# A change to a kernel

A Trainium2 kernel in Tile. Each change is traced through the code before it is run; then its result is given, and at the end why.

## The inputs

From the reference program:

~~~python
D_MODEL = 1024
BATCH = 1
SEQ = 1024
DEPTH = 2
DEC_BATCH = 8
DEC_SEQ = 16
PAST_LEN = 512
CHUNK = 64
Q_BLOCK = 128
N_MEM = 256
MLA_HEADS = 4
MLA_NOPE = 128
MLA_ROPE = 64
MLA_V = 128
MLA_Q_RANK = 384
MLA_KV_RANK = 256
MLA_WIDTH = MLA_HEADS * MLA_V
FOX_HEADS = 4
FOX_DIM = 64
FOX_WIDTH = FOX_HEADS * FOX_DIM
MEM_HEADS = 4
MEM_DIM = 64
MEM_WIDTH = MEM_HEADS * MEM_DIM
D_MIX = MLA_WIDTH + FOX_WIDTH + MEM_WIDTH
ROPE_THETA = 10000.0
NORM_EPS = 1e-6
NEG_INF = -1e30
MLA_SCALE = (MLA_NOPE + MLA_ROPE) ** -0.5
FOX_SCALE = FOX_DIM ** -0.5
MEM_SCALE = MEM_DIM ** -0.5
DEEPNORM_ALPHA = (2 * DEPTH) ** 0.25
DEEPNORM_BETA = (8 * DEPTH) ** -0.25
IN_SPLITS = (MLA_Q_RANK, MLA_KV_RANK, MLA_ROPE, MLA_WIDTH,
             FOX_WIDTH, FOX_WIDTH, FOX_WIDTH, FOX_HEADS, FOX_WIDTH,
             MEM_WIDTH, MEM_WIDTH)
D_IN = sum(IN_SPLITS)
kernel_name = 'hybrid_mla_fox_mem_streaming_step'
_drawn_inputs = setup_inputs
def setup_inputs(seed: int = 0) -> dict:
    key = jax.random.key(seed)
    ks = jax.random.split(key, 24)
    f32 = jnp.float32
    nrm = lambda k, shape: jax.random.normal(k, shape, dtype=f32)
    return {
        'x_prompt': nrm(ks[0], (BATCH, SEQ, D_MODEL)),
        'x_sample': nrm(ks[1], (DEC_BATCH, DEC_SEQ, D_MODEL)),
        'cache_mla_latent': nrm(ks[2], (DEPTH, DEC_BATCH, PAST_LEN, MLA_KV_RANK)),
        'cache_mla_krope': nrm(ks[3], (DEPTH, DEC_BATCH, PAST_LEN, MLA_ROPE)),
        'cache_fox_k': nrm(ks[4], (DEPTH, DEC_BATCH, PAST_LEN, FOX_HEADS, FOX_DIM)),
        'cache_fox_v': nrm(ks[5], (DEPTH, DEC_BATCH, PAST_LEN, FOX_HEADS, FOX_DIM)),
        'cache_fox_logf': jax.nn.log_sigmoid(3.0 + nrm(ks[6], (DEPTH, DEC_BATCH, PAST_LEN, FOX_HEADS))),
        'cache_mem_k': nrm(ks[7], (DEPTH, DEC_BATCH, N_MEM, MEM_HEADS, MEM_DIM)),
        'cache_mem_v': nrm(ks[8], (DEPTH, DEC_BATCH, N_MEM, MEM_HEADS, MEM_DIM)),
        'mem_prompt': nrm(ks[9], (BATCH, N_MEM, D_MODEL)),
        'w_in': nrm(ks[10], (DEPTH, D_MODEL, D_IN)) * D_MODEL ** -0.5,
        'b_fox_f': 3.0 + 0.5 * nrm(ks[11], (DEPTH, FOX_HEADS)),
        'mla_q_norm': 1.0 + 0.01 * nrm(ks[12], (DEPTH, MLA_Q_RANK)),
        'mla_kv_norm': 1.0 + 0.01 * nrm(ks[13], (DEPTH, MLA_KV_RANK)),
        'w_uq': nrm(ks[14], (DEPTH, MLA_Q_RANK, MLA_HEADS * (MLA_NOPE + MLA_ROPE))) * MLA_Q_RANK ** -0.5,
        'w_ukv': nrm(ks[15], (DEPTH, MLA_KV_RANK, MLA_HEADS * (MLA_NOPE + MLA_V))) * MLA_KV_RANK ** -0.5,
        'w_mem_kv': nrm(ks[16], (DEPTH, D_MODEL, 2 * MEM_WIDTH)) * D_MODEL ** -0.5,
        'w_out': nrm(ks[17], (DEPTH, D_MIX, D_MODEL)) * (D_MIX ** -0.5 * DEEPNORM_BETA),
        'ln_g': 1.0 + 0.01 * nrm(ks[18], (DEPTH, D_MODEL)),
        'ln_b': 0.01 * nrm(ks[19], (DEPTH, D_MODEL)),
    }
def setup_inputs(seed=0):
    import zlib
    import numpy as np
    out = dict(_drawn_inputs(seed))
    spreads = {}
    factors = {'cache_mla_latent': 3.771,
     'cache_mla_krope': 7.307,
     'cache_fox_k': 2.768,
     'cache_fox_logf': 8.0,
     'cache_mem_k': 4.762,
     'cache_mem_v': 3.72,
     'mla_q_norm': 8.0,
     'mla_kv_norm': 5.693,
     'w_uq': 2.893,
     'ln_g': 4.092,
     'ln_b': 4.099}
    for name, (base, spread) in spreads.items():
        noise = np.random.default_rng([zlib.crc32(name.encode()), seed]).standard_normal(out[name].shape)
        drawn = base * np.exp(spread * noise) if base else spread * noise
        out[name] = __import__('jax').numpy.asarray(drawn.astype(out[name].dtype))
    for name, factor in factors.items():
        out[name] = (out[name] * factor).astype(out[name].dtype)
    return out
~~~

## The kernel

This version passes the check below. Parts that the changes do not touch are left out, as marked.

~~~python
from contextlib import ExitStack
import numpy as np
import concourse.bass as bass
import concourse.tile as tile
from concourse import mybir
from concourse._compat import with_exitstack
F32 = mybir.dt.float32
F32R = mybir.dt.float32r
AF = mybir.ActivationFunctionType
ALU = mybir.AluOpType
AX = mybir.AxisListType.X
P = 128
D = 1024
L = 2
NT = 8
NB = 8
TS = 16
PAST = 512
NMEM = 256
RQ = 384
RKV = 256
EPS = 1e-6
MLA_SCALE = float((128 + 64) ** -0.5)
S64 = 0.125
ALPHA = float((2 * L) ** 0.25)
BIG = 1e30
C_Q, C_KV, C_KR, C_GM = 0, 384, 640, 704
C_FQ, C_FK, C_FV, C_FL, C_GF = 1216, 1472, 1728, 1984, 1988
C_MQ, C_GE = 2244, 2500
EARLY, LRW = 612, 306
U_SLOTS = 25
W_SLOTS = 9
EM = (4,6,8)
PD = 1
X_SLOTS = 10
P_SLOTS = 5
T_SLOTS = 2
ETAIL = 2
NXD = 2
PER = 4
PERF = 1
BGF = True
PERL = 2
PERQ = 2
PERT = 8
GE0 = 4
ZPER = 1
ST_BUFS = 4
XST_BUFS = 4
G_BUFS = 2
TH_BUFS = 3
SPR_BUFS = 3
QV_BUFS = 2
LAGM = 1
LAGF = 1
LAGA = 1
KVF = True
MEMBG = False
PERM = 1
QLN = 1
QLR = 4
PERR = 0
GTF = 0
WM0 = 2
WG1 = 1
WMQ = 2
QPO = True
RPOOL = (1, 3, 5, 7)
PRE = 9
JF = (2,3,1,0)
JA = (0,2,1,3)
TURN = (3,7)
class Enc:
    def __init__(self, tc, ctx, ins, outs):
# ... lines 75 to 78 left out
        pool = lambda name, bufs, **kw: ctx.enter_context(tc.tile_pool(name=name, bufs=bufs, **kw))
        self.cst = pool("cst", 1)
        self.up = pool("up", U_SLOTS)
        self.wp = pool("wp", W_SLOTS)
        self.xp = pool("xp", X_SLOTS)
        self.sp = pool("sp", 2)
        self.dr = pool("dr", 1, space=bass.MemoryType.DRAM)
        self.ps_s = pool("ps_s", 3, space=bass.MemoryType.PSUM)
# ... lines 87 to 94 left out
    def nm(self, s):
        self.n += 1
        return f"{s}_{self.n}"
    def u(self, shape, dt=F32, name="u"):
        return self.up.tile(shape, dt, tag="u", name=self.nm(name))
    def w(self, shape, dt=F32, name="w"):
        return self.wp.tile(shape, dt, tag="w", name=self.nm(name))
    def x(self, shape, dt=F32, name="x"):
        return self.xp.tile(shape, dt, tag="x", name=self.nm(name))
    def pw(self, shape, dt=F32, name="pw"):
        return self.sp.tile(shape, dt, tag="pw", bufs=P_SLOTS, name=self.nm(name))
    def ptw(self):
        return self.sp.tile([P, 2, 512], F32R, tag="ptw", bufs=T_SLOTS, name=self.nm("ptw"))
    def st(self, shape, dt=F32, name="st"):
        return self.sp.tile(shape, dt, tag="st", bufs=ST_BUFS, name=self.nm(name))
    def xst(self, shape, dt=F32, name="xst"):
        return self.sp.tile(shape, dt, tag="xst", bufs=XST_BUFS, name=self.nm(name))
    def g(self, shape, dt=F32, name="g"):
        return self.sp.tile(shape, dt, tag="g", bufs=G_BUFS, name=self.nm(name))
    def th(self, shape, dt=F32, name="th"):
        return self.sp.tile(shape, dt, tag="th", bufs=TH_BUFS, name=self.nm(name))
    def col(self, w=1, name="col"):
        return self.sp.tile([P, w], F32, tag=f"col{w}", bufs=4, name=self.nm(name))
    def xcol(self, w=1, name="xcol"):
        return self.sp.tile([P, w], F32, tag=f"xcol{w}", bufs=4, name=self.nm(name))
    def pss(self):
        return self.ps_s.tile([P, 512], F32, tag="s", name=self.nm("pss"))
    def pst(self):
        return self.ps_t.tile([P, 512], F32, tag="t", name=self.nm("pst"))
    def pso(self):
        return self.ps_o.tile([P, 256], F32, tag="o", name=self.nm("pso"))
    def psx(self):
        return self.ps_x.tile([P, 512], F32, tag="x", name=self.nm("psx"))
    def psj(self):
        return self.psw()[:, 0:256]
    def psw(self):
        return self.pss() if self.bg else self.psx()
    def load(self, dst, src):
        self.nc.sync.dma_start(dst, src)
    def store(self, dst, src):
        self.nc.sync.dma_start(dst, src)
    def f(self, ap):
        return ap.bitcast(F32)
    def split(self, hi, lo, ps, scale=None):
        nc = self.nc
        if scale is None:
            nc.scalar.copy(hi, ps)
            nc.vector.tensor_tensor(lo, ps, self.f(hi), op=ALU.subtract)
        else:
            nc.scalar.activation(hi, ps, AF.Copy if isinstance(scale, float) else AF.Identity, scale=scale)
            nc.vector.scalar_tensor_tensor(lo, ps, scale, self.f(hi), op0=ALU.mult, op1=ALU.subtract)
    def wsplit(self, hi, lo, raw):
        self.nc.scalar.copy(hi, raw)
        self.wn += 1
        dve = self.wdve if self.wdve < 2 else self.wn % 2
        (self.nc.vector if dve else self.nc.gpsimd).tensor_tensor(lo, raw, self.f(hi), op=ALU.subtract)
    def mm3(self, ps, pairs, first=True, last=True):
        n = len(pairs)
        for x, ((ah, al), (bh, bl)) in enumerate(pairs):
            self.nc.tensor.matmul(ps, ah, bh, start=first and x == 0, stop=False)
            self.nc.tensor.matmul(ps, ah, bl, start=False, stop=False)
            self.nc.tensor.matmul(ps, al, bh, start=False, stop=last and x == n - 1)
    def mm(self, ps, lhsT, rhs, start=True, stop=True):
        self.nc.tensor.matmul(ps, lhsT, rhs, start=start, stop=stop)
    def tr(self, out, in_):
        k = in_.shape[0]
        self.nc.tensor.transpose(out, in_, self.ident[:k, :k])
    def consts(self):
        nc, i = self.nc, self.i
        c = lambda shape, name: self.cst.tile(shape, F32, name=name)
        self.ident = c([P, P], "ident")
        self.load(self.ident, i["k_ident"])
        self.tri = c([P, P], "tri")
        self.ones = c([P, P], "ones")
        nc.gpsimd.memset(self.ones, 1.0)
        self.mhalf = c([P, 1], "mhalf")
        nc.gpsimd.memset(self.mhalf, -0.5)
        self.cos = c([P, 9, 32], "cos")
        self.sin = c([P, 9, 32], "sin")
    def late_consts(self):
        self.load(self.tri, self.i["k_tri"])
        self.load(self.cos, self.i["k_cos"])
        self.load(self.sin, self.i["k_sin"])
    def xpair(self, tiles, banks=None):
        out = []
        for kh in range(2):
            hi = self.u([P, 4, 256], F32R, "xh")
            lo = self.u([P, 4, 256], F32R, "xl")
            for kk in range(2):
                ps = (banks or [self.pst])[kk % len(banks or "1")]()
                v = ps.rearrange("p (k t) -> p k t", k=2)
                for a in range(2):
                    for b in range(2):
                        k = kh * 4 + kk * 2 + a
                        self.tr(v[:, a, b * P:(b + 1) * P], tiles[b][:, k * P:(k + 1) * P])
                self.split(hi[:, kk * 2:kk * 2 + 2, :], lo[:, kk * 2:kk * 2 + 2, :], v)
            out.append((hi, lo))
        return out
    def xsample(self, t):
        hi = self.u([P, 8, P], F32R, "xsh")
        lo = self.u([P, 8, P], F32R, "xsl")
        for kk in range(2):
            ps = self.pst()
            v = ps.rearrange("p (k t) -> p k t", k=4)
            for a in range(4):
                k = kk * 4 + a
                self.tr(v[:, a, :], t[:, k * P:(k + 1) * P])
            self.split(hi[:, kk * 4:kk * 4 + 4, :], lo[:, kk * 4:kk * 4 + 4, :], v)
        return hi, lo
    def xtok(self, X, i, k):
        if i == 8:
            return tuple(t[:, k, :] for t in X[4])
        return tuple(t[:, k % 4, (i % 2) * P:(i % 2 + 1) * P] for t in X[i // 2][k // 4])
    def wprep(self, src, parts):
        out = []
        n = sum(p[1] for p in parts)
        kn = 4 if n > P else 8
        for k0 in range(0, 8, kn):
            shape = [P, kn, n if n <= P or n > 256 else 256]
            raw = self.w(shape, name="raw")
            d0 = 0
            for c0, wd in parts:
                self.load(raw[:, :, d0:d0 + wd],
                          src[k0 * P:(k0 + kn) * P, c0:c0 + wd].rearrange("(k p) n -> p k n", p=P))
                d0 += wd
            hi = self.w(shape, F32R, "wh")
            lo = self.w(shape, F32R, "wl")
            self.wsplit(hi[:, :, :n], lo[:, :, :n], raw[:, :, :n])
            out += [(hi[:, k], lo[:, k]) for k in range(kn)]
        return out
    def tokproj(self, ps, X, i, W, n):
        self.mm3(ps[:, :n], [(self.xtok(X, i, k), tuple(t[:, :n] for t in W[k])) for k in range(8)])
    def featproj(self, ps, X, j, W, f):
        self.mm3(ps, [(tuple(t[:, f * P:(f + 1) * P] for t in W[k]),
                       tuple(t[:, k % 4, :] for t in X[j][k // 4])) for k in range(8)])
    def mem_prep(self, l):
        nc = self.nc
        M = []
        tiles = []
# ... lines 234 to 237 left out
        M = []
        for k in range(4):
            hi, lo = self.x([P, 2, 256], F32R, "mxh"), self.x([P, 2, 256], F32R, "mxl")
            v = (self.pss if k % 2 else self.pst)().rearrange("p (k t) -> p k t", k=2)
            for a in range(2):
                for b in range(2):
                    self.tr(v[:, a, b * P:(b + 1) * P], tiles[b][:, (2 * k + a) * P:(2 * k + a + 1) * P])
            self.split(hi, lo, v)
            M.append((hi, lo))
        yield
        def proj(ps, t, W):
            self.mm3(ps, [(tuple(m[:, k % 2, t * P:(t + 1) * P] for m in M[k // 2]), W[k])
                          for k in range(8)])
        KH = [self.x([P, 2, 256], F32R, "mkh") for _ in range(2)]
        KL = self.x([P, 2, 256], F32R, "mkl")
        V = [self.x([P, 4, P], F32R, "mv") for _ in range(2)]
        W = self.wprep(self.i["w_mem_kv"][l], [(0, 256)])
        for t in range(2):
            ps = self.psj()
            proj(ps, t, W)
            s = self.sp.tile([P, 4, 2, 64], F32, tag="spr", bufs=SPR_BUFS, name=self.nm("kd"))
            nc.scalar.copy(s, ps.rearrange("p (h d) -> p h d", h=4).unsqueeze(2).broadcast_to([P, 4, 2, 64]))
            self.store(self.o["p_mem_k"][l, 0, t * P:(t + 1) * P], s[:, :, 0, :])
            pt = self.pst()
            v = pt.rearrange("p (h t) -> p h t", h=4)
            for h in range(4):
                self.tr(v[:, h, :], s[:, h].rearrange("p a d -> p (a d)"))
            kc = slice(t * P, (t + 1) * P)
            for e in range(2):
                r = slice(e * 64, e * 64 + 64)
                nc.scalar.copy(KH[e][:, :, kc], v[:, e::2, :])
                nc.vector.tensor_tensor(KL[r, :, kc], v[r, e::2, :], self.f(KH[e][r, :, kc]), op=ALU.subtract)
        yield
        W = self.wprep(self.i["w_mem_kv"][l], [(256, 256)])
        for t in range(2):
            ps = self.psj()
            proj(ps, t, W)
            s = self.st([P, 256])
            nc.scalar.copy(s, ps)
            self.store(self.o["p_mem_v"][l, 0, t * P:(t + 1) * P], s.rearrange("p (h d) -> p h d", h=4))
            v = s.rearrange("p (h d) -> p h d", h=4)
            nc.vector.tensor_copy(V[t][:, :, 0:64], v)
            nc.gpsimd.tensor_tensor(V[t][:, :, 64:128], v, self.f(V[t][:, :, 0:64]), op=ALU.subtract)
        self.mkv = KH, KL, V
        yield
    def qproj(self, X, W, f, q, scale):
        nc = self.nc
        for j in range(4):
            ps = self.psj()
            self.featproj(ps, X, j, W, f)
            c = slice(j * 256, (j + 1) * 256)
            for e in range(2):
                a, b = slice(e * 64, e * 64 + 64), slice(64 - e * 64, 128 - e * 64)
                nc.scalar.activation(q[e][a, c], ps[a, :], AF.Copy, scale=scale)
                nc.vector.scalar_tensor_tensor(q[e][b, c], ps[a, :], scale, self.f(q[e][a, c]), op0=ALU.mult, op1=ALU.subtract)
    def gates(self, l, X, c0, chunks, more=None):
        nc = self.nc
        W = self.wprep(self.i["w_in"][l], [(c0, 256)])
        for j in range(4):
# ... lines 297 to 306 left out
            for f in range(2):
# ... lines 308 to 321 left out
                yield
    def gate(self, c, j, r=slice(0, P)):
        g = self.g([P, 256])
        self.load(g[r], self.gd[c][r, j * 256:(j + 1) * 256])
        return g
    def norm(self, p, sm, col):
        rs = col()
        self.nc.vector.reciprocal(rs, sm)
        self.nc.gpsimd.tensor_scalar(p, p, rs, 1.0, op0=ALU.mult, op1=ALU.mult)
    def xsoft(self, pss, p, n):
        self.soft(pss, p, n, self.xcol, [(0, 512), (512, 640)] if n == 640 else None)
    def cuts(self, n):
        m = n if n <= 512 else (512 if n != 640 else 320)
        return [(0, m)] + ([(m, n)] if m < n else [])
    def soft(self, pss, p, n, col=None, cut=None):
# ... lines 337 to 341 left out
        for x, (a, b) in enumerate(cut):
            nc.vector.tensor_reduce(nmx[:, x:x + 1], pss[x][:, :b - a], axis=AX, op=ALU.max, negate=True)
        if two:
            nc.vector.tensor_tensor(nmx[:, 0:1], nmx[:, 0:1], nmx[:, 1:2], op=ALU.min)
# ... lines 346 to 350 left out
    def soft_bias(self, pss, p, n, col=None):
        nc = self.nc
        col = col or self.col
        nmx, sm = col(2), col()
        cut = [(0, min(n, 512))] + ([(512, n)] if len(pss) == 2 else [])
        for x, (a, b) in enumerate(cut):
            nc.vector.tensor_tensor_reduce(out=p[:, a:b], in0=pss[x][:, :b - a], in1=p[:, a:b], op0=ALU.add, op1=ALU.min, scale=1.0,
                                           scalar=nmx[:, 0:1] if x else 3.0e38, accum_out=nmx[:, x:x + 1])
        nc.scalar.activation(p[:, :n], p[:, :n], AF.Exp, bias=nmx[:, len(cut) - 1:len(cut)], scale=-1.0, accum_out=sm)
        self.norm(p[:, :n], sm, col)
    def pv(self, Ps, nks, mmf):
# ... lines 362 to 364 left out
        for g in range(0, nkb, 2):
# ... lines 366 to 368 left out
            for kb in order[g:g + 2]:
# ... lines 370 to 373 left out
                if both > 1:
                    pieces.append((kb, slice(c, c + w), slice(qs[0] * P, 256), kb == 0, kb == order[-1]))
                else:
                    pieces += [(kb, slice(c + (x - qs[0]) * P, c + (x - qs[0] + 1) * P), slice(x * P, (x + 1) * P),
                                kb == 0, kb == nks[x] - 1) for x in qs]
                c += w
            pt = self.ptw()
            self.split(pt[:, 0, :c], pt[:, 1, :c], ps[:, :c])
            for kb, cs, qc, first, last in pieces:
                mmf(pt, cs, kb, qc, first, last)
    def pv64(self, po, v, pt, cs, qc, first, last, thin):
        h, l = pt[:, 0, cs], pt[:, 1, cs]
        if thin:
            self.mm(po[0:64, qc], v[:, 0:64], h, first, False)
            self.mm(po[0:64, qc], v[:, 64:128], h, False, False)
            self.mm(po[0:64, qc], v[:, 0:64], l, False, last)
        elif first:
            self.mm(po[:, qc], v, h, True, False)
            self.mm(po[0:64, qc], v[:, 0:64], l, False, False)
        else:
            self.mm(po[0:64, qc], v[:, 0:64], l, False, False)
            self.mm(po[:, qc], v, h, False, last)
    def o64(self, ps, c, e, j, thin=False):
        nc = self.nc
        r = slice(e * 64, e * 64 + 64)
        g = self.gate(c, j, r)
        t = self.th([P, 256])
        if thin:
            nc.vector.tensor_tensor(t[r], ps[0:64, :], g[r], op=ALU.mult)
        else:
            nc.scalar.copy(t[64:128, :], ps[64:128, :])
            nc.vector.tensor_tensor(t[0:64, :], ps[0:64, :], t[64:128, :], op=ALU.add)
            nc.vector.tensor_tensor(t[r], t[0:64, :], g[r], op=ALU.mult)
        self.store(self.md[j][r, c, :], t[r])
    def mem_attn(self, q, KV, h):
        nc = self.nc
        KH, KL, V = KV
        e = h % 2
        r = slice(e * 64, e * 64 + 64)
        for j in range(4):
            ps = self.pss()
            pr = self.pw([P, 2, 256], name="pm")
            nmx, sm = self.col(2), self.col(2)
            for x in range(2):
                tk = slice((2 * j + x) * P, (2 * j + x + 1) * P)
                s = ps[:, x * 256:(x + 1) * 256]
                self.mm(s, q[:, tk], KH[e][:, h // 2, :], True, False)
                self.mm(s, q[r, tk], KL[r, h // 2, :], False, True)
            nc.vector.tensor_reduce(nmx, ps.rearrange("p (x k) -> p x k", x=2), axis=AX, op=ALU.max, negate=True)
            for x in range(2):
                nc.scalar.activation(pr[:, x, :], ps[:, x * 256:(x + 1) * 256], AF.Exp, bias=nmx[:, x:x + 1], accum_out=sm[:, x:x + 1])
            rs = self.col(2)
            nc.vector.reciprocal(rs, sm)
            for x in range(2):
                nc.gpsimd.tensor_scalar(pr[:, x, :], pr[:, x, :], rs[:, x:x + 1], 1.0, op0=ALU.mult, op1=ALU.mult)
            def later(j=j, pr=pr):
                po = self.pso()
                def f(pt, cs, kb, qc, first, last):
                    self.pv64(po, V[kb][:, h, :], pt, cs, qc, first, last, False)
                self.pv([pr[:, 0, :], pr[:, 1, :]], (2, 2), f)
                self.o64(po, 6 + h // 2, e, j)
            yield later
    def fox_kv(self, l, X, p):
        nc = self.nc
        more = [(EARLY + 46, 46)] if p else [(C_FL, 4), (EARLY, 46)]
        W = self.wprep(self.i["w_in"][l], [(C_FK + p * P, P), (C_FV + p * P, P)] + more)
        wide = 302 if p else 306
        if p == 0:
            self.early = self.u([P, 9, 96], name="early")
        KH = [self.u([P, 2, 512], F32R, "fkh") for _ in range(2)]
        KL = [self.x([P, 512], F32R, "fkl") for _ in range(2)]
        V = [self.x([P, 2, 2, P], F32R, "fv") for _ in range(4)]
        pt = None
        for i in range(9):
            ps = self.psw()
            self.tokproj(ps, X, i, W, wide)
            nc.scalar.copy(self.early[:, i, p * 50:p * 50 + wide - 256], ps[:, 256:wide])
            kd = self.sp.tile([P, 2, 2, 64], F32, tag="spr", bufs=SPR_BUFS, name=self.nm("kd"))
            pk = ps[:, 0:P].rearrange("p (h d) -> p h d", h=2)
            pv = ps[:, P:256].rearrange("p (h d) -> p h d", h=2)
# ... lines 454 to 469 left out
            v = V[i // 2][:, i % 2]
            nc.vector.tensor_copy(v[:, :, 0:64], s)
            nc.gpsimd.tensor_tensor(v[:, :, 64:128], s, self.f(v[:, :, 0:64]), op=ALU.subtract)
            if i % 2 == 0:
                pt = self.pst()
            pv2 = pt.rearrange("p (h t) -> p h t", h=2)
            for e in range(2):
                self.tr(pv2[:, e, (i % 2) * P:(i % 2 + 1) * P], kd[:, e].rearrange("p a d -> p (a d)"))
            if i % 2 == 1:
                kh = KH[i // 4]
                kc = slice((i // 2 % 2) * 256, (i // 2 % 2) * 256 + 256)
                nc.scalar.copy(kh[:, :, kc], pv2)
                for e in range(2):
                    r = slice(e * 64, e * 64 + 64)
                    nc.vector.tensor_tensor(KL[i // 4][r, kc], pv2[r, e, :], self.f(kh[r, e, kc]), op=ALU.subtract)
            yield
        self.fkv = KH, KL, V
    def fox_attn(self, q, KV, h, ckb, ncq):
        nc = self.nc
        KH, KL, V = KV
        e = h % 2
        r = slice(e * 64, e * 64 + 64)
        for j in JF:
            pr = []
            for x in range(2):
                i = 2 * j + x
                n = (i + 1) * P
                tk = slice(i * P, (i + 1) * P)
                p = self.pw([P, D], name="pf")
                nc.gpsimd.tensor_scalar(p[:, :n], ckb[:, :n], 1.0, ncq[:, h, i:i + 1], op0=ALU.mult, op1=ALU.add)
                nc.gpsimd.affine_select(p[:, n - P:n], p[:, n - P:n], pattern=[[-1, P]], compare_op=ALU.is_ge,
                                        fill=BIG, base=0, channel_multiplier=1)
                pss = []
                for a in range(0, n, 512):
                    b = min(n, a + 512)
                    ps = self.pss()
                    self.mm(ps[:, :b - a], q[:, tk], KH[a // 512][:, e, 0:b - a], True, False)
                    self.mm(ps[:, :b - a], q[r, tk], KL[a // 512][r, 0:b - a], False, True)
                    pss.append(ps)
                self.soft_bias(pss, p, n)
                pr.append(p)
            def later(j=j, pr=pr):
                po = self.pso()
                def f(pt, cs, kb, qc, first, last):
                    self.pv64(po, V[kb // 2][:, kb % 2, e, :], pt, cs, qc, first, last, j == 0)
                self.pv(pr, (2 * j + 1, 2 * j + 2), f)
                self.o64(po, 4 + h // 2, e, j, j == 0)
            yield later
    def forget(self, l):
        nc = self.nc
        bf = self.sp.tile([P, 4], F32, tag="bf", bufs=1, name=self.nm("bf"))
# ... lines 521 to 533 left out
        nc.vector.scalar_tensor_tensor(t, t, 2.0, uu, op0=ALU.add, op1=ALU.mult)
        nc.vector.scalar_tensor_tensor(x, x, 0.0, t, op0=ALU.min, op1=ALU.subtract)
        self.store(self.o["p_logf"][l, 0].rearrange("(i p) h -> p i h", p=P), x[:, 0:8, :])
        self.store(self.o["s_logf"][l].rearrange("b t h -> (b t) h"), x[:, 8, :])
# ... lines 538 to 542 left out
        ps = self.psj()
        v = ps[:, 0:32].rearrange("p (i h) -> p i h", i=8)
        self.mm(v, self.tri, x[:, 0:8, :], True, False)
        self.mm(v, self.ones, ex, False, True)
        cum = self.sp.tile([P, 4, 8], F32, tag="cum", bufs=1, name=self.nm("cum"))
        ncq = self.sp.tile([P, 4, 8], F32, tag="ncq", bufs=1, name=self.nm("ncq"))
# ... lines 549 to 557 left out
    def ckb(self, h):
        t = self.u([P, D], name="ckb")
        self.load(t, self.ckd[h:h + 1, :].partition_broadcast(P))
        return t
    def rope(self, dst, src, i, nh, eng):
        c = self.cos[:, i, :].unsqueeze(1).broadcast_to([P, nh, 32])
        s = self.sin[:, i, :].unsqueeze(1).broadcast_to([P, nh, 32])
        t = [self.sp.tile([P, 4, 32], F32, tag="th", bufs=TH_BUFS, name=self.nm("rt"))[:, :nh, :] for _ in range(2)]
        x1, x2 = src[:, :, 0:32], src[:, :, 32:64]
        eng.tensor_tensor(t[0], x2, s, op=ALU.mult)
        eng.tensor_tensor(t[1], x2, c, op=ALU.mult)
        eng.tensor_tensor(dst[:, :, 0:32], x1, c, op=ALU.mult)
        eng.tensor_tensor(dst[:, :, 32:64], x1, s, op=ALU.mult)
        eng.tensor_tensor(dst[:, :, 0:32], dst[:, :, 0:32], t[0], op=ALU.subtract)
        eng.tensor_tensor(dst[:, :, 32:64], dst[:, :, 32:64], t[1], op=ALU.add)
    def rstd(self, ss, n):
        self.nc.gpsimd.tensor_scalar(ss, ss, 1.0 / n, EPS, op0=ALU.mult, op1=ALU.add)
        self.nc.gpsimd.tensor_tensor(ss, ss, self.mhalf, op=ALU.pow)
    def lowrank(self, l, X):
        nc = self.nc
        o = self.o
        H = [self.u([P, 2, 512], name="h") for _ in range(5)]
# ... lines 580 to 583 left out
        HY = self.u([P, 8, P], name="hy")
# ... lines 585 to 588 left out
        W = self.wprep(self.i["w_in"][l], [(0, LRW)])
# ... lines 590 to 594 left out
        W = self.wprep(self.i["w_in"][l], [(LRW, LRW)])
        qg = self.sp.tile([P, 3], F32, tag="qg", bufs=1, name=self.nm("qg"))
# ... lines 597 to 623 left out
        def turn(src, tl):
            pt = self.pst()
            for a, i in enumerate(tl):
                self.tr(pt[:, a * P:(a + 1) * P], src(i))
            return pt
        cq = lambda c: lambda i: H[i // 2][:, i % 2, c * P:(c + 1) * P]
        krs = lambda i: kr[:, i].rearrange("p a d -> p (a d)")
        CQ, LT = [], []
        for n, i in enumerate(order):
# ... lines 633 to 649 left out
            if g == 0:
                CQ += [(self.u([P, D], F32R, "cqh"), self.u([P, D], F32R, "cql")) for _ in range(3)]
                LT += [(self.u([P, D], F32R, "lth"), self.u([P, D], F32R, "ltl")) for _ in range(2)]
                KRH = self.u([P, D], F32R, "krh")
                KRL = self.u([P, D], F32R, "krl")
            if g == 1:
                self.wq0 = self.wmla("w_uq", l, 0, 3)
            tl = range(g * 4, g * 4 + 4)
            cs = slice(g * 512, g * 512 + 512)
            for c in range(3):
                self.split(CQ[c][0][:, cs], CQ[c][1][:, cs], turn(cq(c), tl), scale=qg[:, c:c + 1])
            for c in range(2):
                lt = (lambda i: H[i // 2][:, i % 2, RQ:512]) if c == 0 else lambda i: HY[:, i, :]
                self.split(LT[c][0][:, cs], LT[c][1][:, cs], turn(lt, tl))
            self.split(KRH[:, cs], KRL[:, cs], turn(krs, tl))
            for a in range(2):
                self.store(o["p_lat"][l, 0, g * 512 + a * 256:g * 512 + a * 256 + 256, 0:P].rearrange("(a p) r -> p a r", p=P),
# ... lines 667 to 671 left out
    def wrope(self, l, t):
        wq = self.i["w_uq"][l].rearrange("(k p) (h c) -> p k h c", p=P, h=4)
        tv = t.rearrange("p k (h c) -> p k h c", h=4)
        for k in range(3):
            self.load(tv[:, k], wq[:, k, :, 128:192])
    def qrope(self, l, CQ):
# ... lines 678 to 683 left out
        QR = [self.u([P, D], F32R, "qr") for _ in range(4)]
        pt = None
        for i in range(8):
# ... lines 687 to 694 left out
            if i % 2 == 1:
                c = slice((i // 2) * 256, (i // 2 + 1) * 256)
                for h in range(4):
                    e, g = h % 2, h // 2
                    a, b = slice(e * 64, e * 64 + 64), slice(64 - e * 64, 128 - e * 64)
                    self.split(QR[h][a, c], QR[h][b, c], v[a, g, :], scale=MLA_SCALE)
                yield
        self.qr = QR
    def qturn(self, ps, i, alloc):
        s = alloc([P, 4, 64], name="qs")
        self.nc.scalar.copy(s, ps.rearrange("p (h c) -> p h c", h=4))
        q = alloc([P, 4, 64], name="qrt")
        self.rope(q, s, i, 4, self.nc.gpsimd if i in RPOOL else self.nc.vector)
        return q
    def s_qrope(self, l, dst):
        w = self.w([P, 3, 256], name="wr")
        self.wrope(l, w)
        ps = self.psj()
# ... lines 713 to 718 left out
        Q = self.pw([64, 4, 2, 64], name="qrs")
# ... lines 720 to 723 left out
    def qput(self, q, h, src, scale=1.0):
        self.nc.scalar.activation(q[:, :, :, h * TS:(h + 1) * TS], src.rearrange("p (a b t) -> p a b t", b=2, t=TS), AF.Copy, scale=scale)
    def qlat(self, l, dst):
        nc = self.nc
        QL = self.pw([P, 2, 4, 2, 64], name="ql")
# ... lines 729 to 752 left out
    def mla_v(self, l, LT, p):
# ... lines 754 to 760 left out
        V = [(self.u([P, 4, 2, P], F32R, "vh"), self.u([P, 4, 2, P], F32R, "vl")) for _ in range(2)]
        for i in range(8):
            ps = self.psj()
            self.mm3(ps, [(tuple(t[:, i * P:(i + 1) * P] for t in LT[c]), (wt[:, 0, c, :], wt[:, 1, c, :])) for c in range(2)])
            self.split(V[i // 4][0][:, i % 4], V[i // 4][1][:, i % 4], ps.rearrange("p (h d) -> p h d", h=2))
        return V
    def wmla(self, src, l, h, k):
        w = self.i[src][l].rearrange("(k p) (h c) -> p k h c", p=P, h=4)
        raw = self.w([P, k, P], name="raw")
        self.load(raw, w[:, :, h, 0:P])
        wt = self.w([P, 2, k, P], F32R, "wqk")
        self.wsplit(wt[:, 0], wt[:, 1], raw)
        return wt
    def mla_x(self, src, l, X, h, alloc, scale=None, wt=None):
        k = len(X)
        wt = self.wmla(src, l, h, k) if wt is None else wt
        T = (alloc([P, D], F32R, "xnh"), alloc([P, D], F32R, "xnl"))
        for c in (slice(0, 512), slice(512, D)):
            ps = self.psw()
            self.mm3(ps, [((wt[:, 0, x, :], wt[:, 1, x, :]), tuple(t[:, c] for t in X[x])) for x in range(k)])
            self.split(T[0][:, c], T[1][:, c], ps, scale=scale)
        return T
    def mla_attn(self, Q, K, QR, KR, V, h):
        nc = self.nc
        e = h % 2
        r = slice(e * 64, e * 64 + 64)
        for j in JA:
            pr = []
            for x in range(2):
                i = 2 * j + x
                n = (i + 1) * P
                tk = slice(i * P, (i + 1) * P)
                pss = []
                for a, b in self.cuts(n):
                    ps = self.pss()
                    s = ps[:, :b - a]
                    self.mm(s, Q[0][:, tk], K[0][:, a:b], True, False)
                    self.mm(s, Q[0][:, tk], K[1][:, a:b], False, False)
                    self.mm(s, Q[1][:, tk], K[0][:, a:b], False, False)
                    self.mm(s, QR[:, tk], KR[0][:, a:b], False, False)
                    self.mm(s, QR[r, tk], KR[1][r, a:b], False, True)
                    if b == n:
                        nc.vector.memset(ps[0:64, n - a - 64:n - a], -BIG)
                    pss.append(ps)
                p = self.pw([P, D], name="pa")
                self.soft(pss, p, n)
                pr.append(p)
            def later(j=j, pr=pr):
                po = self.pso()
                def f(pt, cs, kb, qc, first, last):
                    vh, vl = (t[:, kb % 4, e, :] for t in V[kb // 4])
                    self.mm(po[:, qc], vh, pt[:, 0, cs], first, False)
                    self.mm(po[:, qc], vh, pt[:, 1, cs], False, False)
                    self.mm(po[:, qc], vl, pt[:, 0, cs], False, last)
                self.pv(pr, (2 * j + 1, 2 * j + 2), f)
                g = self.gate(h, j)
                nc.vector.tensor_tensor(g, po, g, op=ALU.mult)
                self.store(self.md[j][:, h, :], g)
            yield later
    def spr(self, dt=F32):
        return self.sp.tile([P, 640], dt, tag="spr", bufs=SPR_BUFS, name=self.nm("spr"))
    def mask(self, kind, p):
        t = self.xst([P, P], name="msk")
        self.load(t, self.i["k_msk"][:, kind, p, :])
        return t
    def s_keys(self, src, x):
        raw = self.x([P, 2, 256], name="kraw")
        self.load(raw, src.rearrange("(a p) d -> p a d", p=P))
        pt = self.psx()
        v = pt.rearrange("p (c t) -> p c t", c=2)
        for c in range(2):
            for a in range(2):
                self.tr(v[:, c, a * P:(a + 1) * P], raw[:, a, c * P:(c + 1) * P])
        kt = self.x([P, 2, 256], name="kT")
        (self.nc.scalar.copy if x else self.nc.vector.tensor_copy)(kt, v)
        return kt
    def s_vals(self, src):
        raw = self.x([P, 2, 256], name="vraw")
        self.load(raw, src.rearrange("(a p) d -> p a d", p=P))
        return raw
    def s_q(self, kind, n, p):
        t = self.sp.tile([P, 3, P], F32, tag="qv", bufs=QV_BUFS, name=self.nm("qv"))
        self.load(t[:, :2], self.qd[kind][:, :2, p])
        if n == 3:
            self.load(t[0:64, 2], self.qd[kind][0:64, 2, p])
            self.load(t[64:128, 2, 64:128], self.qd[kind][0:64, 2, p, 64:128])
        return t
    def s_row(self, b, c):
        return slice(b * 64 + c * 32, b * 64 + c * 32 + 32)
    def s_scores_heads(self, ps, q, K):
        for a in range(len(K[0])):
            for b in range(2):
                for c in range(2):
                    r = self.s_row(b, c)
                    self.mm(ps[r, a * 256:(a + 1) * 256], q[:, c, r], K[b][a][:, c, :])
    def s_scores_heads_new(self, o, q, new):
        for b in range(2):
            for c in range(2):
                r = self.s_row(b, c)
                self.mm(o[r, :], q[:, c, r], new[:, c * P:(c + 1) * P])
    def s_scores(self, ps, q, K, kr):
        for a in range(len(K[0])):
            cols = slice(a * 256, (a + 1) * 256)
            for c in range(3):
                for b in range(2):
                    r = slice(b * 64, b * 64 + 64)
                    if c < 2:
                        self.mm(ps[r, cols], q[:, c, r], K[b][a][:, c, :], c == 0, False)
                    else:
                        self.mm(ps[r, cols], q[r, 2, r], kr[r, cols], False, True)
    def s_scores_new(self, o, q, new, kr):
        for c in range(2):
            self.mm(o, q[:, c, :], new[:, c * P:(c + 1) * P], c == 0, False)
        self.mm(o, q[0:64, 2, :], kr, False, True)
    def s_pv(self, p, nk, src, new, heads):
        nkb = 2 * nk + (new is not None)
# ... lines 877 to 883 left out
        V = [[self.s_vals(src(b, a)) for a in range(nk)] for b in range(2)]
        yield
        po = self.psx()[:, 0:P if heads else 256]
        for kb in range(nkb):
            first, last = kb == 0, kb == nkb - 1
            for b in range(2):
# ... lines 890 to 894 left out
                else:
                    r = slice(b * 64, b * 64 + 64)
                    self.mm(po[r, :], ph[:, kb * P + b * 64:kb * P + b * 64 + 64], v, first, last)
        yield
# ... lines 899 to 905 left out
    def s_query(self, s, c, dst, scale):
        pt = self.pst()
        self.tr(pt[:, 0:P], s)
        bd = self.x([P, 4, 2, 64], name="bd")
        self.nc.gpsimd.memset(bd, 0.0)
        for e in range(2):
            r = slice(e * 64, e * 64 + 64)
            self.qput(bd[r], 2 * c + e, pt[r, 0:P], scale)
        self.store(dst[:, c], bd.rearrange("p a b r -> p a (b r)"))
    def s_diag(self, pt, ot, p):
        for c in range(2):
            for e in range(2):
                r = slice(e * 64, e * 64 + 64)
                src = pt[r, 0:P].rearrange("p (b h t) -> p b h t", b=2, h=4)[:, :, 2 * c + e, :]
                dst = ot[r, c, p * 32:(p + 1) * 32].rearrange("p (b t) -> p b t", b=2)
                (self.nc.vector.tensor_copy if e else self.nc.scalar.copy)(dst, src)
    def s_mem(self, l):
        kv = lambda n, b, a: self.i[n][l, b].rearrange("t h d -> t (h d)")
        self.sx = self.sp.tile([P, 3, 256], F32, tag="sx", bufs=1, name=self.nm("sx"))
        ot = self.sx[:, 0, :].rearrange("p (c t) -> p c t", c=2)
        for p in range(4):
            K = []
# ... lines 928 to 931 left out
            def scores(p=p, K=K, q=q):
                pr = self.spr()
                ps = self.psx()
                self.s_scores_heads(ps, q, K)
                self.xsoft([ps], pr, 256)
                yield
                for pt in self.s_pv(pr, 1, lambda b, a: kv("cache_mem_v", 2 * p + b, a), None, True):
                    yield
                self.s_diag(pt, ot, p)
            yield scores
    def s_cum(self, l):
# ... lines 943 to 952 left out
        ps = self.pss()
        pn = self.pss()
        v = lambda t: t.rearrange("p b h -> p (b h)")
        for k in range(4):
            o = ps[0:32, k * P:(k + 1) * P]
            self.mm(o, v(lc[:, k]), self.tri, True, k == 0)
            if k:
                self.mm(o, v(ex[:, k - 1]), self.ones, False, True)
        o = pn[0:32, 0:TS]
        self.mm(o, v(ln), self.tri[0:TS, 0:TS], True, False)
        self.mm(o, v(ex[:, 3]), self.ones[:, 0:TS], False, True)
        s = self.spr()
# ... lines 965 to 967 left out
    def s_foxnew(self, s, p):
        pt = self.pst()
        self.tr(pt[:, 0:P], s)
        new = self.st([P, P], name="fnew")
        self.nc.scalar.copy(new, pt[:, 0:P])
        self.store(self.fnd[:, p * P:(p + 1) * P], new)
    def s_fox(self, l):
        nc = self.nc
        cq = self.sp.tile([P, 4], F32, tag="scq", bufs=1, name=self.nm("scq"))
# ... lines 977 to 983 left out
        for p in range(4):
            K = []
# ... lines 986 to 1012 left out
    def s_mla(self, l):
        nc = self.nc
        A = self.sx
        OL = self.u([P, 2, 4, P], name="ol")
        lat = lambda b, a: self.i["cache_mla_latent"][l, b, a * 256:(a + 1) * 256]
        for p in range(4):
            K = []
# ... lines 1020 to 1025 left out
            KR = self.x([P, 512], name="krs")
# ... lines 1027 to 1032 left out
            q = self.s_q(2, 3, p)
            def scores(p=p, K=K, KR=KR, q=q):
                pr = self.spr()
                pss = [self.psx(), self.psx()]
# ... lines 1037 to 1049 left out
    def s_mla_out(self, l):
        nc = self.nc
        OL = self.ol
# ... lines 1053 to 1065 left out
        def units():
            yield from self.s_mem(l)
            yield "flush"
            while self.stage < 1:
                yield
            self.nc.gpsimd.tensor_copy(self.otf[:, 2:4], self.sx[:, 0, :].rearrange("p (c t) -> p c t", c=2))
            yield from self.s_fox(l)
            while self.stage < 2:
                yield
            yield from self.s_mla(l)
# ... lines 1076 to 1090 left out
    def wout(self, l):
        WO = []
        for e in range(8):
            raw = self.w([P, D], name="raw")
            self.load(raw, self.i["w_out"][l, e * P:(e + 1) * P, :])
            hi = self.u([P, D], F32R, "woh")
            lo = self.u([P, D], F32R, "wol")
            self.wsplit(hi, lo, raw)
            WO.append((hi, lo))
        return WO
# ... lines 1101 to 1152 left out
    def layer(self, l, X, xin, after, early, more=None):
        nc = self.nc
        w_in = self.i["w_in"][l]
        d = lambda shape, name, dt=F32: self.dr.tile(shape, dt, name=self.nm(name))
# ... lines 1157 to 1166 left out
        def drain(g):
            for _ in g:
                pass
        def attn(units, lag, *fills):
            last = []
            for later in units:
                for fill, per in fills:
                    for _ in range(per):
                        next(fill, None)
                if len(last) == lag:
                    last.pop(0)()
                last.append(later)
            for later in last:
                later()
# ... lines 1181 to 1189 left out
        W = self.wprep(w_in, [(C_MQ, 256)])
        QM = [self.u([P, D], F32R, "qm") for _ in range(4)]
        for f in range(2):
            self.qproj(X, W, f, QM[2 * f:2 * f + 2], S64)
        ps = self.psj()
# ... lines 1195 to 1199 left out
        def memu():
            for h in range(4):
                yield from self.mem_attn(QM[h], self.mkv, h)
# ... lines 1203 to 1205 left out
        def kvf():
            if KVF:
                yield from kv
            yield from gf
# ... lines 1210 to 1218 left out
        for p in range(2):
# ... lines 1220 to 1225 left out
            KV = self.fkv
            W = self.wprep(w_in, [(C_FQ + p * P, P)])
            QF = [self.u([P, D], F32R, "qf") for _ in range(2)]
# ... lines 1229 to 1234 left out
            def foxu():
                for e in range(2):
                    h = 2 * p + e
                    yield from self.fox_attn(QF[e], KV, h, self.ckb(h), ncq)
# ... lines 1239 to 1242 left out
        def step(n):
            for _ in range(n):
                next(sg, None)
        for x, _ in enumerate(self.lowrank(l, X)):
            if x > 0:
                step(PERL)
        CQ, LT, KR = self.lr
        ql = self.qlat(l, self.qd[2][:, 0:2])
        Q = []
# ... lines 1252 to 1258 left out
        for _ in self.qrope(l, CQ):
# ... lines 1260 to 1263 left out
        QR = self.qr
        self.stage = 2
        step(PERQ)
        V = [self.mla_v(l, LT, 0), None]
        step(PERQ)
        K = [self.mla_x("w_ukv", l, LT, 0, self.w), None, None, None]
# ... lines 1270 to 1284 left out
        def fill(all=False):
            for _ in range(1000 if all else PERT):
                next(sg, None)
# ... lines 1288 to 1290 left out
    def main(self):
        i, o = self.i, self.o
        xs = i["x_sample"].rearrange("b t d -> (b t) d")
        yd = [self.dr.tile([P, D], F32, name=self.nm("yd")) for _ in range(9)]
        x0 = lambda t: xs if t == 8 else i["x_prompt"][0, t * P:(t + 1) * P, :]
        X = []
        def xload(j):
            tl = []
            for b in range(2):
                t = self.pw([P, D], name="x")
                self.load(t, x0(2 * j + b))
                tl.append(t)
            X.append(self.xpair(tl, [self.pst, self.pss]))
        def more():
            for j in range(1, 4):
                xload(j)
                if j == 2:
                    self.late_consts()
                yield
            t = self.pw([P, D], name="x")
            self.load(t, x0(8))
            X.append(self.xsample(t))
            yield
# ... lines 1314 to 1334 left out
        def after1(t, y):
            if t < 8:
                self.store(o["yp"][0, t * P:(t + 1) * P, :], y)
                return
            for c in (slice(0, 512), slice(512, D)):
                self.store(o["ys"].rearrange("b t d -> (b t) d")[:, c], y[:, c])
        self.layer(0, X, x0, after0, self.mem_prep(1), more())
        self.layer(1, nx, lambda t: yd[t], after1, iter(()))
_INS = ['x_prompt', 'x_sample', 'cache_mla_latent', 'cache_mla_krope', 'cache_fox_k', 'cache_fox_v', 'cache_fox_logf',
        'cache_mem_k', 'cache_mem_v', 'mem_prompt', 'w_in', 'b_fox_f', 'mla_q_norm', 'mla_kv_norm', 'w_uq', 'w_ukv',
        'w_mem_kv', 'w_out', 'ln_g', 'ln_b']
_OUTS = [("yp", (1, 1024, 1024)), ("ys", (8, 16, 1024)),
# ... lines 1347 to 1375 left out
def tile_kernel(ctx, tc, ins, outs):
    Enc(tc, ctx, ins, outs).main()
def kernel(**inputs):
# ... lines 1379 to 1385 left out
    for n, a in given.items():
        arrays[f"in_{n}_dram"] = a
        ins[n] = nc.dram_tensor(f"in_{n}_dram", a.shape, mybir.dt.from_np(a.dtype), kind="ExternalInput").ap()
    for x, (n, shape) in enumerate(_OUTS):
        outs[n] = nc.dram_tensor(f"out_{x}_dram", shape, F32, kind="ExternalOutput").ap()
# ... lines 1391 to 1395 left out
~~~

## The check

Each version is built for the chip and then run in the instruction-level simulator with its race detector on. The run must end, and the outputs must be finite and agree with the reference within bounds. A version can fail by a data race, a semaphore race, a deadlock, NaN or inf, wrong values, a read of memory that it has not written, or a refusal by the build. The simulator fills memory that was never written with NaN and refuses most reads of bytes that still belong to an earlier tile. Tile gives a tile its slot at its first write; tiles of one tag take their slots in the order in which the code first writes them, while other ready work may be reordered; a deadlock over slots is found when the kernel is built.

## Change 1, to the kernel above

~~~diff
--- before.py
+++ after.py
@@ -249,7 +249,7 @@
             self.mm3(ps, [(tuple(m[:, k % 2, t * P:(t + 1) * P] for m in M[k // 2]), W[k])
                           for k in range(8)])
         KH = [self.x([P, 2, 256], F32R, "mkh") for _ in range(2)]
-        KL = self.x([P, 2, 256], F32R, "mkl")
+        KL = [self.x([P, 2, 256], F32R, "mkl") for _ in range(2)]
         V = [self.x([P, 4, P], F32R, "mv") for _ in range(2)]
         W = self.wprep(self.i["w_mem_kv"][l], [(0, 256)])
         for t in range(2):
@@ -264,9 +264,7 @@
                 self.tr(v[:, h, :], s[:, h].rearrange("p a d -> p (a d)"))
             kc = slice(t * P, (t + 1) * P)
             for e in range(2):
-                r = slice(e * 64, e * 64 + 64)
-                nc.scalar.copy(KH[e][:, :, kc], v[:, e::2, :])
-                nc.vector.tensor_tensor(KL[r, :, kc], v[r, e::2, :], self.f(KH[e][r, :, kc]), op=ALU.subtract)
+                self.split(KH[e][:, :, kc], KL[e][:, :, kc], v[:, e::2, :])
         yield
         W = self.wprep(self.i["w_mem_kv"][l], [(256, 256)])
         for t in range(2):
@@ -409,7 +407,6 @@
         nc = self.nc
         KH, KL, V = KV
         e = h % 2
-        r = slice(e * 64, e * 64 + 64)
         for j in range(4):
             ps = self.pss()
             pr = self.pw([P, 2, 256], name="pm")
@@ -418,7 +415,7 @@
                 tk = slice((2 * j + x) * P, (2 * j + x + 1) * P)
                 s = ps[:, x * 256:(x + 1) * 256]
                 self.mm(s, q[:, tk], KH[e][:, h // 2, :], True, False)
-                self.mm(s, q[r, tk], KL[r, h // 2, :], False, True)
+                self.mm(s, q[:, tk], KL[e][:, h // 2, :], False, True)
             nc.vector.tensor_reduce(nmx, ps.rearrange("p (x k) -> p x k", x=2), axis=AX, op=ALU.max, negate=True)
             for x in range(2):
                 nc.scalar.activation(pr[:, x, :], ps[:, x * 256:(x + 1) * 256], AF.Exp, bias=nmx[:, x:x + 1], accum_out=sm[:, x:x + 1])
@@ -441,7 +438,7 @@
         if p == 0:
             self.early = self.u([P, 9, 96], name="early")
         KH = [self.u([P, 2, 512], F32R, "fkh") for _ in range(2)]
-        KL = [self.x([P, 512], F32R, "fkl") for _ in range(2)]
+        KL = [self.u([P, 2, 512], F32R, "fkl") for _ in range(2)]
         V = [self.x([P, 2, 2, P], F32R, "fv") for _ in range(4)]
         pt = None
         for i in range(9):
@@ -476,19 +473,14 @@
             for e in range(2):
                 self.tr(pv2[:, e, (i % 2) * P:(i % 2 + 1) * P], kd[:, e].rearrange("p a d -> p (a d)"))
             if i % 2 == 1:
-                kh = KH[i // 4]
                 kc = slice((i // 2 % 2) * 256, (i // 2 % 2) * 256 + 256)
-                nc.scalar.copy(kh[:, :, kc], pv2)
-                for e in range(2):
-                    r = slice(e * 64, e * 64 + 64)
-                    nc.vector.tensor_tensor(KL[i // 4][r, kc], pv2[r, e, :], self.f(kh[r, e, kc]), op=ALU.subtract)
+                self.split(KH[i // 4][:, :, kc], KL[i // 4][:, :, kc], pv2)
             yield
         self.fkv = KH, KL, V
     def fox_attn(self, q, KV, h, ckb, ncq):
         nc = self.nc
         KH, KL, V = KV
         e = h % 2
-        r = slice(e * 64, e * 64 + 64)
         for j in JF:
             pr = []
             for x in range(2):
@@ -504,7 +496,7 @@
                     b = min(n, a + 512)
                     ps = self.pss()
                     self.mm(ps[:, :b - a], q[:, tk], KH[a // 512][:, e, 0:b - a], True, False)
-                    self.mm(ps[:, :b - a], q[r, tk], KL[a // 512][r, 0:b - a], False, True)
+                    self.mm(ps[:, :b - a], q[:, tk], KL[a // 512][:, e, 0:b - a], False, True)
                     pss.append(ps)
                 self.soft_bias(pss, p, n)
                 pr.append(p)
@@ -783,7 +775,6 @@
     def mla_attn(self, Q, K, QR, KR, V, h):
         nc = self.nc
         e = h % 2
-        r = slice(e * 64, e * 64 + 64)
         for j in JA:
             pr = []
             for x in range(2):
@@ -798,7 +789,7 @@
                     self.mm(s, Q[0][:, tk], K[1][:, a:b], False, False)
                     self.mm(s, Q[1][:, tk], K[0][:, a:b], False, False)
                     self.mm(s, QR[:, tk], KR[0][:, a:b], False, False)
-                    self.mm(s, QR[r, tk], KR[1][r, a:b], False, True)
+                    self.mm(s, QR[:, tk], KR[1][:, a:b], False, True)
                     if b == n:
                         nc.vector.memset(ps[0:64, n - a - 64:n - a], -BIG)
                     pss.append(ps)
~~~

### Trace

1. The hunks, in order.
 - `mem_prep`: `KL` goes from one `[P, 2, 256]` tile of tag `x` to two, one per e.
 - `mem_prep` loop: the half-row subtract becomes `self.split(KH[e][:, :, kc], KL[e][:, :, kc], v[:, e::2, :])` over 128 partitions.
 - `mem_attn`: `r` goes; the low matmul reads `q[:, tk]` and `KL[e][:, h // 2, :]`, K=128 in place of 64.
 - `fox_kv`: `KL` moves from two `x` tiles `[P, 512]` to two `u` tiles `[P, 2, 512]`; its writes become one `split`.
 - `fox_attn`: `r` goes; the low matmul reads all rows and index e of `KL`.
 - `mla_attn`: `r` goes; `QR[:, tk]` against `KR[1][:, a:b]`.
 PSUM tags, semaphores and DRAM tiles are not edited.

2. Memory keys, values. Does the lower or upper half of `KL[e]` hold the right thing? `s` broadcasts each head's 64 columns twice (`broadcast_to([P, 4, 2, 64])`), so each transpose puts the same key on rows 0-63 and 64-127. `v[:, e::2, :]` for e=1 takes heads 1 and 3, stored at indices 0 and 1, and the reader uses `h // 2`. For t=0, `kc` is 0:128; for t=1, 128:256; all 256 columns are written. `qproj` puts the high part of q on `a` and the low part on `b`. The old pair gave (qh+ql)·kh + qh·kl; the new one adds ql·kl, which is closer to the exact product. Each half has a writer and the numbers agree.

3. The operands of that `split`: ScalarE copies PSUM to `hi`, VectorE reads one PSUM tensor and one SBUF tensor at the same partitions, and writes SBUF. The Trainium skill's PSUM page limits VectorE to one PSUM tensor input, which holds here. Tile orders the copy before the subtract through `hi`, and serializes two engines on the bank of `pt`. The removed blocks carry no hand-written waits.

4. Tag `x` in `mem_prep`, 10 slots. First writes: eight `M` tiles, then `KH[0]`, `KL[0]` (10), `KH[1]` (11), `KL[1]` (12), `V[0]`, `V[1]`. Can the eleventh get a slot? `M` is last read by the value projection, which reads neither `KH` nor `KL`; its matmuls can be scheduled ahead, with `psj`, `st` and `w` tiles of their own. The old order also had `KH[1]` as the eleventh, and this path supplies eight slots at once. After that six are held, so the added tile finds a place. Later, mem 6 plus fox `V` 4 is 10, against 5 + 6 = 11 previously, so pressure here falls by one.

5. Fox keys, values. `pv2` is `[P, 2, 256]`, filled half at i even and half at i odd from `kd[:, e]`, again read as (a d), 128 columns; the lines that fill `kd` are left out, but `KH`'s full-row use with stacked q needs it duplicated. i=1 writes columns 0:256 of tile 0, i=3 columns 256:512, i=5 and i=7 those of tile 1. At i=4 in `fox_attn`, n=640: tile 0 columns 0:512 and tile 1 columns 0:128, all written. The shapes and indices match.

6. MLA. `self.split(KRH[:, cs], KRL[:, cs], turn(krs, tl))` fills both on all 128 rows from the (a d) view, g=0 and g=1 covering 0:1024. `QR[h]` has high rows at `a` and low rows at `b`, so `QR[:, tk]` against `KR[1]` adds the product low by low. No tile is added, and the region is written before `mla_attn` reads it.

7. Tag `u`, `U_SLOTS = 25`. A slot is 4 KiB, the size of `xh` `[P, 4, 256]`, and the new `[P, 2, 512]` fits one slot; the question is the count. `X` in layer 0: `xpair` makes two kh times (hi, lo) = 4 tiles, four pairs make 16, and `xsample` adds 2, total 18. When are they released? `tokproj` reads `X` in `fox_kv` for p=0 and p=1, and `self.lowrank(l, X)` runs after the `for p in range(2)` loop. So all 18 are held through both fox attentions. `early` is one more: p=1's `fox_kv` still writes `self.early[:, i, p * 50:...]`, so it is held past p=0's attention. That is 19.

8. During memory attention: 19 + `QM` 4 = 23, then `KH[0]` 24 and `KL[0]` 25 at i=1, `KH[1]` 26 and `KL[1]` 27 at i=5. Is this already stuck? `QM[0]` is last read by the scores of head 0 and `QM[1]` by those of head 1, neither of which needs `fkv`. So both slots come back, and memory attention itself does not close a cycle. The exact fill rate is in left-out lines of `layer`, but these readers do not depend on it.

9. Fox attention of p=0. The live `u` tiles are `X` 18, `early` 1, `KH` 2, `KL` 2, giving 23. Then `QF = [self.u([P, D], F32R, "qf") for _ in range(2)]`: 25. `qproj` writes both of them in each j, so both hold slots before the scores. Then `yield from self.fox_attn(QF[e], KV, h, self.ckb(h), ncq)` needs `t = self.u([P, D], name="ckb")`: the 26th.

10. Can one of the 25 be freed before `ckb(0)` has a slot? First unit: j = `JF[0]` = 2, i=4, n=640. Its `p` is written by `nc.gpsimd.tensor_scalar(p[:, :n], ckb[:, :n], ...)`, and `soft_bias` reads `p` together with the scores. Without `ckb` no `p` is made and no score bank is released; `pss` has 3 slots, i=4 takes two and i=5 one, and the matmuls stop. `QF[0]` is read by head 0's later units (j=3, 1, 0), so it stays. `KH` and `KL` are read by heads 0 and 1. `X` and `early` wait for p=1's `fox_kv` and `lowrank`.

11. Could p=1's keys or `lowrank` be scheduled ahead to release `X`? `lowrank` needs five `H` tiles and `HY` of the same tag, first written after `ckb(0)` in code order, so they cannot pass it. p=1's `KH` and `KL` are likewise later or, if pulled forward by a fill, only raise the count. An order with `ckb` ahead of `QF` changes nothing: the same 26 are needed together. Before the change the sum was 18+1+2+2+1 = 24, with one slot left for the next `ckb`. `lowrank` gives 18+1+5+1 = 25, which also agrees with the constant.

12. Weighing. The changed arithmetic is sound, operand rules hold and tag `x` is relieved. The certain fault is the slot count of tag `u`: `ckb(0)` waits for a slot whose release waits for attention that reads `ckb(0)`. It does not depend on schedule, and the build's slot allocation meets it before any value is computed. Left-out lines of `layer` do not alter the live set that the printed readers fix. The forecast is a deadlock over slots found at the build.

Verdict before the run: it deadlocks (chance of passing: 4 in 100).

### Result

The version deadlocked.

~~~text
DeadlockException: Deadlock detected!
Tile qg_2898_14768 (needed by I-14769, InstDMACopy from kernel.py::133) is waiting for a slot of tag 'qg' of pool 'sp' (bufs=1); all of that tag's slots are held by qg_1022_5367.
Tile g_551_2943 (needed by I-2944, InstDMACopy from kernel.py::133) is waiting for a slot of tag 'g' of pool 'sp' (bufs=2); all of that tag's slots are held by g_498_2713, g_528_2843.
Tile ckb_447_2508 (needed by I-2509, InstDMACopy from kernel.py::133) is waiting for a slot of tag 'u' of pool 'up' (bufs=25); all of that tag's slots are held by early_188_1101, fkh_189_1102, fkh_190_1103, fkl_191_1104, fkl_192_1105, qf_437_2356, qf_438_2357, xh_123_574, xh_127_590, xh_12_106, xh_16_122, xh_49_175, xh_53_191, xh_65_271, xh_69_287, xl_124_575, xl_128_591, xl_13_107, xl_17_123, xl_50_176, xl_54_192, xl_66_272, xl_70_288, xsh_138_668, xsl_139_669.
Tile pss_456_2537 (needed by I-2538, InstMatmult from kernel.py::158) is waiting for a slot of tag 's' of pool 'ps_s' (bufs=3); all of that tag's slots are held by pss_449_2515, pss_450_2518, pss_455_2534.
Tile wh_711_3812 (needed by I-3814, InstTensorCopy from kernel.py::147) is waiting for a slot of tag 'w' of pool 'wp' (bufs=9); all of that tag's slots are held by raw_710_3810, wh_461_2550, wh_464_2556, wh_664_3453, wh_667_3461, wl_462_2551, wl_465_2557, wl_665_3454, wl_668_3462.
If the tiles on a line above must be live at the same time, raise bufs= for their tag or give some of them another tag.
  line 1382, in kernel: with _tile.TileContext(nc, schedule_with_timeline_sim=True) as tc:
~~~

## Trying a fix

Steps 9 and 10 found it. The tag 'u' line is theirs: 18 tiles of `X`, `early`, two each of `fkh`, `fkl` and `qf` hold all 25, while `ckb_447_2508` waits. One must leave `u`; moving `ckb` to equally large `w` slots keeps both low-part tiles and every slot count.

~~~diff
--- before.py
+++ after.py
@@ -549,5 +549,5 @@
         return ncq
     def ckb(self, h):
-        t = self.u([P, D], name="ckb")
+        t = self.w([P, D], name="ckb")
         self.load(t, self.ckd[h:h + 1, :].partition_broadcast(P))
         return t
~~~

Fox attention then needs exactly 25 `u` tiles for either p, and both heads' `ckb` leave that tag. In `w`, a gate projection likely holds four split tiles and a raw one; with `ckb` that is six of nine. `w` already carries [P, D] tiles, so space does not grow. The risk is a left-out fill that takes a `u` tile during fox attention, where no spare slot remains, or more `w` tiles than counted. Chance of passing: 77 in 100.

The patched version passed the check.

The pass confirms that moving `ckb` out of tag `u` cures the fault; the patched version was not run on a chip. All of the change stays. "One must leave `u`" is too strong, since the message also offers raising `bufs=`. "Equally large" is false: `wprep` with 306 columns makes a `w` slot 4896 bytes, against 4096 for `u`. Given up is a `w` slot for weights loaded ahead. The count of six rests on left-out lines.

## Why change 1 failed

The rule, from the code and the message: tiles of one tag that must be live together may not outnumber its bufs. When all slots of a tag are held and another tile of it waits, at least one holder must be releasable without that waiting tile. Before the change the fox low parts lay in tag `x`, so tag `u` needed 24 with the first `ckb`, which left one slot spare.

On a chip. The build stops while the instructions are being ordered, so no program exists and nothing reaches a chip.

The trace in hindsight. Steps 7, 9 and 10 decided it, and the message lists exactly the holders that they counted.

Step 4 holds: once `M` is released, memory `KH` 2, `KL` 2 and `V` 2 are six. Its later sums also recount, 10 now against 11 before. That 11 against 10 slots is demand on the tag, not tiles that must all be live together, since the version before the change passed. The message lists no wait on tag `x`.

Step 8 left the fill rate to unprinted lines of `layer`; step 5 left `kd` to unprinted lines of `fox_kv`. The first result settles the slot doubt. The arithmetic of steps 2, 5 and 6 was first run in the patched version, which keeps those lines and passed.

To carry over. When a change moves tiles to another tag, add up that tag's tiles live at its fullest point, here X, `early`, keys, `qf` and the first `ckb`, and check whether any holder can be released without the tile that waits.
